# Four-layer hybrid decoder with gated linear attention, Griffin and Mamba blocks

A Trainium2 kernel in Tile, and a series of changes to it. Each change is traced through the code, then its result is given.

Weights stream through `wraw` by DMA from the sync queue, are split into high and low `F32R` halves, and feed `mm3`, which forms each product from three matmuls into a PSUM bank. In `mamba`, eight calls of `group(g)` take six projected tiles each (group 0 takes four of them from `g0`); `sink` handles a tile and then calls `step(6 * g + m)`. Every group leaves a five-stage generator `ssd` in `slots`, and `step` advances the generators listed for its number, so one group's state-space work is traced between later products. The fifth stage writes a sum of squares to `ssqs[g // 4][:, g % 4, lo:]`; `rstd` converts a half in place, `normed` writes the normalised tiles to `mh[0]` (`X`) or `mh[1]` (`Z`), and `bouta` and `boutb` read these. Dependences follow the order in which the code is traced, with `issue_after` adding edges, and a pool slot is reused once its tile's readers are done.

## The inputs

The reference program's inputs, by name, type and shape:

~~~text
x: float32 [1, 256, 1024]
w_in: float32 [2, 1024, 2594]
cmp_pos: float32 [2, 2, 32, 64]
cmp_w1: float32 [2, 2, 2048, 64]
cmp_w2: float32 [2, 2, 64, 64]
gla_w_gate2: float32 [2, 16, 192]
gla_b_gate: float32 [2, 192]
gla_norm_g: float32 [2, 384]
pool_w: float32 [2, 4, 64, 64]
pool_scale: float32 [2, 256]
w_out: float32 [2, 1024, 1024]
ln1_g: float32 [2, 1024]
ln1_b: float32 [2, 1024]
w_up: float32 [2, 1024, 4096]
w_down: float32 [2, 4096, 1024]
ln2_g: float32 [2, 1024]
ln2_b: float32 [2, 1024]
meta_tokens_2: float32 [16, 1024]
l0_mix_pre_norm_2: float32 [1024]
l0_mix_post_norm_2: float32 [1024]
l0_w_in_2: float32 [1024, 3328]
l0_lru_conv_w_2: float32 [4, 1024]
l0_lru_conv_b_2: float32 [1024]
l0_lru_w_a_2: float32 [8, 128, 128]
l0_lru_b_a_2: float32 [1024]
l0_lru_w_x_2: float32 [8, 128, 128]
l0_lru_b_x_2: float32 [1024]
l0_lru_lambda_2: float32 [1024]
l0_attn_sinks_2: float32 [16]
l0_w_out_2: float32 [2048, 1024]
l0_ffn_pre_norm_2: float32 [1024]
l0_ffn_post_norm_2: float32 [1024]
l0_ffn_w_up_2: float32 [1024, 5632]
l0_ffn_conv_w_2: float32 [3, 5632]
l0_ffn_conv_b_2: float32 [5632]
l0_ffn_w_down_2: float32 [2816, 1024]
l1_mix_pre_norm_2: float32 [1024]
l1_mix_post_norm_2: float32 [1024]
l1_w_in_2: float32 [1024, 6176]
l1_ssm_conv_w_2: float32 [4, 4096]
l1_ssm_conv_b_2: float32 [4096]
l1_dt_bias_2: float32 [32]
l1_a_log_2: float32 [32]
l1_d_skip_2: float32 [32]
l1_gate_norm_2: float32 [2048]
l1_w_out_2: float32 [2048, 1024]
l1_ffn_pre_norm_2: float32 [1024]
l1_ffn_post_norm_2: float32 [1024]
l1_ffn_w_up_2: float32 [1024, 5632]
l1_ffn_conv_w_2: float32 [3, 5632]
l1_ffn_conv_b_2: float32 [5632]
l1_ffn_w_down_2: float32 [2816, 1024]
~~~

## The kernel

This version passes the check below. Parts that the changes do not touch are left out, as marked.

~~~python
from contextlib import ExitStack
import numpy as np
import concourse.bass as bass
import concourse.tile as tile
from concourse import mybir
F32 = mybir.dt.float32
F32R = mybir.dt.float32r
U32 = mybir.dt.uint32
AF = mybir.ActivationFunctionType
OP = mybir.AluOpType
AX = mybir.AxisListType
PSUM = bass.MemoryType.PSUM
L = 2
D = 1024
T1 = 256
NEG = -1.0e30
ALPHA = float(4.0 ** 0.25)
LN_EPS = 1e-5
WARM = 12
EPS = 1e-6
def _fm_chunks(w, per):
    k, m = w.shape
    n = m // (128 * per)
    a = w.reshape(k // 128, 128, n, per, 128)
    return np.ascontiguousarray(a.transpose(2, 1, 3, 0, 4)).reshape(n, 128, -1)
def _row_chunks(w, nk):
    k, m = w.shape
    a = w.reshape(k // (128 * nk), nk, 128, m)
    return np.ascontiguousarray(a.transpose(0, 2, 1, 3)).reshape(k // (128 * nk), 128, -1)
def _cols(v):
    return np.ascontiguousarray(np.asarray(v).reshape(-1, 128).T)
OFF = np.cumsum([0, 384, 768, 18, 192, 192, 384, 16, 384, 256])
# ... lines 33 to 46 left out
TM, FMC = _w_in_groups()
TMC = [len(g) for g in TM]
# ... lines 49 to 114 left out
def view(ap, off, dims):
    return bass.AP(tensor=ap.tensor, offset=ap.offset + off, ap=[list(ap.ap[0])] + [list(d) for d in dims])
def weights(a):
    def all_(name, piece=1024):
        for i in range(a[name].shape[0]):
            yield name, i, piece
# ... lines 121 to 149 left out
class Kern:
    def __init__(self, ctx, tc, a, vecs, nvec):
        self.ctx, self.tc, self.nc, self.a, self.vecs = ctx, tc, tc.nc, a, vecs
        E = ctx.enter_context
        self.const = E(tc.tile_pool(name="const", bufs=1))
        self.wraw = E(tc.tile_pool(name="wraw", bufs=3))
        self.whl = E(tc.tile_pool(name="whl", bufs=5))
        self.pp = E(tc.tile_pool(name="pp", bufs=1, space=PSUM))
# ... lines 158 to 161 left out
    def tables(self, name, behind=None):
        with self.tc.issue_after(behind.ins) if behind else ExitStack():
            self.nc.scalar.preload_act_table_set(name)
    def eps(self, v):
        if v not in self.epst:
            t = self.const.tile([128, 1], F32, name=f"c{len(self.epst)}")
            self.nc.vector.memset(t, v)
            self.epst[v] = t
        return self.epst[v]
    def cload(self, name, pool=None, eng=None):
        ap = self.a[name]
        t = (pool or self.const).tile(list(ap.shape), F32, name=name)
        (eng or self.nc.sync).dma_start(t, ap)
        return t
    def v(self, name, k=0, p=128):
        o = self.vecs[name] + k
        return self.vec[0:p, o:o + 1]
    BANKS = {"mm": 2, "a": 2, "b": 1, "c": 1, "d": 2}
    GEMM = ("mm", "mm", "a", "a", "b", "c")
    def bank(self, tag="d"):
        return self.pp.tile([128, 512], F32, tag=tag, bufs=self.BANKS[tag], name=tag)
    def mbank(self):
        return self.bank("mm")
    def gbank(self):
        self.gi += 1
        return self.bank(self.GEMM[self.gi % len(self.GEMM)])
    def wchunk(self, ap, piece=1024):
        key, out = self.ready
        assert key == (ap.tensor.name, ap.offset, piece), (key, ap.tensor.name, ap.offset, piece)
        self.advance()
        return out
    def fetch(self):
        nxt = next(self.order, None)
        if nxt:
            name, i, piece = nxt
            ap = self.a[name][i]
            n = ap.shape[-1]
            raw = self.wraw.tile([128, 2048], F32, tag="raw", name="raw")
            self.dma = self.nc.sync.dma_start(raw[:, :n], ap)
            self.raws.append(((ap.tensor.name, ap.offset, piece), raw, n, piece))
    def advance(self):
# ... lines 203 to 207 left out
        for s in range(0, n, piece):
            h = self.whl.tile([128, 1024], F32R, tag="wh", name="wh")[:, :piece]
            l = self.whl.tile([128, 1024], F32R, tag="wl", name="wl")[:, :piece]
# ... lines 211 to 215 left out
    def warm(self, n, x, behind=None):
        with self.tc.issue_after(behind.ins) if behind else ExitStack():
            d = self.bank()
            for _ in range(n):
                self.nc.tensor.matmul(d[:, 0:128], lhsT=x, rhs=x, start=True, stop=True)
    def mm3(self, out, lh, ll, rh, rl, first, last, **kw):
        mm = self.nc.tensor.matmul
        mm(out, lhsT=lh, rhs=rh, start=first, stop=False, **kw)
        mm(out, lhsT=lh, rhs=rl, start=False, stop=False, **kw)
        self.pe = mm(out, lhsT=ll, rhs=rh, start=False, stop=last, **kw)
    def split(self, xh, xl, x):
        self.nc.scalar.activation(xh, x, AF.Copy)
        self.nc.vector.tensor_tensor(xl, x, xh, op=OP.subtract)
    def layernorm(self, pool, h, g, b, xh, xl, after=None, nd=7):
        nc = self.nc
        V, A = nc.vector, nc.scalar
        nt = lambda name: pool.tile([128, 272], F32, name=name, tag=name, bufs=1)[:, :256]
        z0 = nt("z0")
        csb = pool.tile([128, 272], F32R, name="c", tag="u", bufs=2)[:, :256]
        acc = pool.tile([128, 512], F32, name="acc2", tag="acc2", bufs=1)
        state = {}
        def first(k, y):
            if k == 0:
                V.scalar_tensor_tensor(z0, h[:, 0], ALPHA, y, op0=OP.mult, op1=OP.add)
                cp = self.bank()
                nc.tensor.matmul(cp[:, :256], lhsT=self.ones, rhs=z0, start=True, stop=True)
                A.activation(csb, cp[:, :256], AF.Copy, scale=1.0 / 128)
                V.tensor_tensor(h[:, 0], z0, csb, op=OP.subtract)
            else:
                V.scalar_tensor_tensor(h[:, k], h[:, k], ALPHA, y, op0=OP.mult, op1=OP.add)
        def shift(o):
            nc.tensor.matmul(o, lhsT=self.minus, rhs=csb, start=False, stop=True)
        def add(k, y):
            V.tensor_tensor(h[:, k], y, h[:, k], op=OP.add)
        def stats(k):
            sq = pool.tile([128, 272], F32, name="sq", tag="sq", bufs=3)[:, :256]
# ... lines 252 to 294 left out
    def first_block(self, h, after, late):
        with ExitStack() as c:
            E, tc = c.enter_context, self.tc
            self.c1 = E(tc.tile_pool(name="c1", bufs=1))
            xh, xl = (x[:, :, 0:256] for x in self.X)
            nc = self.nc
            z = self.c1.tile([128, 6, 128], F32, name="azero")
# ... lines 302 to 309 left out
            self.vec = self.c1.tile([128, self.nvec[0]], F32, name="vec1")
            nc.sync.dma_start(self.vec, self.a["vec1"])
            self.k1 = k
            def consts(*names):
                for n in names:
                    k[n] = self.cload(n, self.c1)
            self.minus = self.c1.tile([128, 128], F32R, name="minus")
            nc.scalar.activation(self.minus, self.ident, AF.Copy, scale=-1.0)
            self.consts = [lambda: consts("rope", "rst", "icnt"), lambda: consts("ones64", "nmask", "gmask"), late]
            self.S = self.c1.tile([64, 3, 3, 128], F32, name="S")
            nc.gpsimd.memset(self.S, 0.0)
            self.upad = self.c1.tile([128, 2, 272], F32, name="upad")
            nc.gpsimd.memset(self.upad, 0.0)
            for l in range(L):
                with ExitStack() as c2:
                    self.p1 = c2.enter_context(tc.tile_pool(name="p1", bufs=1))
                    self.w1 = c2.enter_context(tc.tile_pool(name="w1", bufs=2))
                    self.mix1(l, h, xh, xl)
                with ExitStack() as c2:
                    self.p1 = c2.enter_context(tc.tile_pool(name="p1f", bufs=1))
                    self.w1 = c2.enter_context(tc.tile_pool(name="w1f", bufs=2))
                    self.ffn1(l, h, xh, xl, after)
    def mix1(self, l, h, xh, xl):
# ... lines 333 to 335 left out
        V, A = nc.vector, nc.scalar
        sm = p1.tile([128, 64 + 64 + 256 + 192], F32, name="sml", tag="sml", bufs=1)
        (nc.scalar if l else nc.sync).dma_start(sm, a[f"sm{l}"])
        cw1 = p1.tile([128, 2, 16, 64], F32, name="cw1", tag="cw1", bufs=1)
# ... lines 340 to 342 left out
        def stage(i):
            if l == 0:
                with self.tc.issue_after(self.dma.ins):
                    self.consts[i]()
                    if i == 1:
                        cw(nc.sync)
        w2, pos, pw, wg2 = sm[:, 0:64], sm[:, 64:128], sm[:, 128:384], sm[0:16, 384:576]
        def tok(n, evac):
            C = TMC[n]
# ... lines 352 to 368 left out
        def fm(n, evac):
            (wh, wl), = self.wchunk(a[f"winf{l}"][n])
            ps = self.mbank()[:, :256]
            for k in range(8):
                s = slice(k * 128, k * 128 + 128)
                self.mm3(ps, wh[:, s], wl[:, s], xh[:, k], xl[:, k], k == 0, k == 7)
            evac(ps)
        def rope(x):
            tab = k1["rope"]
            ra = w1.tile([128, 2, 6, 16], F32, name="ra", tag="ra", bufs=1)
            rb = w1.tile([128, 2, 6, 16], F32, name="rb", tag="rb", bufs=1)
# ... lines 380 to 386 left out
        def to_T(dst, src):
            for j in range(3):
                b = self.bank()
                for t in range(2):
                    tr(b[:, t * 128:t * 128 + 128], src[:, t, 2 * j:2 * j + 2].rearrange("p a b -> p (a b)"))
                A.activation(dst[:, j], b[:, :256], AF.Copy)
        mh = p1.tile([128, 8, 256], F32R, name="mh", tag="mh")
        ml = p1.tile([128, 8, 256], F32R, name="ml", tag="ml")
        qsb = p1.tile([128, 2, 6, 64], F32, name="qsb", tag="tb")
        gsb = p1.tile([128, 2, 34], F32, name="gsb", tag="gsb")
        qT = p1.tile([128, 3, 256], F32, name="qT", tag="qT")
        def ev_q(t, ps):
            A.activation(qsb[:, t].rearrange("p a b -> p (a b)"), ps[:, :384], AF.Copy)
            V.tensor_copy(gsb[:, t], ps[:, 384:418])
        tok(1, ev_q)
        stage(0)
        glT = p1.tile([16, 256], F32, name="glT", tag="glT")
# ... lines 404 to 407 left out
        gq = p1.tile([64, 3, 256], F32, name="gq", tag="gq")
        gk = p1.tile([64, 3, 256], F32, name="gk", tag="gk")
        for p in range(3):
            def ev(ps, p=p):
                A.activation(gq[:, p], ps[0:64], AF.Copy)
                A.activation(gk[:, p], ps[64:128], AF.Copy)
            fm(1 + p, ev)
        stage(1)
        G = self.gla_front(l, gq, gk, glT, wg2)
        rope(qsb)
        to_T(qT, qsb)
        sg = p1.tile([128, 2, 18], F32, name="sg", tag="sg")
# ... lines 420 to 422 left out
        pl = p1.tile([128, 2, 256], F32, name="pl", tag="pl")
        ic = k1["icnt"].rearrange("p (a b) -> p a b", a=2)
        for p in range(2):
            u = up[:, p]
            fm(7 + p, lambda ps, u=u: A.activation(u[:, 16:], ps, AF.Copy))
            s2, s4, s8 = (w1.tile([128, 512], F32, name="P", tag="P", bufs=3) for _ in range(3))
# ... lines 429 to 442 left out
            t = w1.tile([128, 256], F32, name="pm", tag="og")
# ... lines 444 to 446 left out
        ksb = p1.tile([128, 2, 6, 64], F32, name="ksb", tag="gos")
        tok(0, lambda t, ps: A.activation(ksb[:, t].rearrange("p a b -> p (a b)"), ps[:, :384], AF.Copy))
        rope(ksb)
        kT = p1.tile([128, 3, 256], F32, name="kT", tag="kT")
        to_T(kT, ksb)
        vcT = p1.tile([128, 256], F32, name="vcT", tag="vcT")
        fm(0, lambda ps: A.activation(vcT, ps, AF.Copy))
        tb = [p1.tile([128, 16, 2, 15], F32, name=f"tb{j}", tag=f"tb{j}") for j in range(2)]
# ... lines 455 to 466 left out
        hx = w1.tile([128, 30], F32, name="hx", tag="hx")
        hu = w1.tile([128, 30], F32, name="hu", tag="hu")
# ... lines 469 to 482 left out
        kc = p1.tile([128, 15], F32, name="kc", tag="kc")
        vc = p1.tile([15, 128], F32, name="vc", tag="vc")
        A.activation(kc, cb[:, 0:15], AF.Copy)
        A.activation(vc, vb[0:15, 0:128], AF.Copy)
        vsb = p1.tile([128, 2, 256], F32, name="vsb", tag="vsb")
        tok(2, lambda t, ps: A.activation(vsb[:, t], ps[:, :256], AF.Copy))
        gv = p1.tile([128, 2, 384], F32, name="gv", tag="tb")
        tok(3, lambda t, ps: A.activation(gv[:, t], ps[:, :384], AF.Copy))
        gos = p1.tile([128, 3, 256], F32, name="gos", tag="gos")
        self.gla_back(l, G, gv, gos)
        self.nsa(l, qT, kT, kc, vsb, vc, sg, mh, ml)
        big = p1.tile([128, 2048], F32, name="big", tag="cw1")
        gs = big[:, 0:768].rearrange("p (a t) -> p a t", a=3)
        for p in range(3):
            og = w1.tile([128, 256], F32, name="og", tag="og")
# ... lines 498 to 504 left out
        def last(m, o):
            add(m, o)
            stats(m)
# ... lines 508 to 524 left out
    def ffn1(self, l, h, xh, xl, after):
        nc, a, p1, w1 = self.nc, self.a, self.p1, self.w1
        V, A = nc.vector, nc.scalar
        hh = p1.tile([128, 32, 256], F32R, name="hh", tag="hh")
        hl = p1.tile([128, 32, 256], F32R, name="hl", tag="hl")
        def relu2(m, o):
            r = w1.tile([128, 256], F32, name="r", tag="r")
            v = w1.tile([128, 256], F32, name="v", tag="v")
            A.activation(r, o, AF.Relu)
            V.tensor_tensor(v, r, r, op=OP.mult)
            self.split(hh[:, m], hl[:, m], v)
# ... lines 536 to 562 left out
    def sigm_from_neg(self, out, nx):
        A = self.nc.scalar
        A.activation(out, nx, AF.Exp)
        A.activation(out, out, AF.Ln, bias=1.0)
        A.activation(out, out, AF.Exp, scale=-1.0)
    def nsa(self, l, qT, kT, kc, vsb, vc, sg, mh, ml):
# ... lines 569 to 572 left out
        for t in range(2):
            W = 128 * (t + 1)
            q = slice(t * 128, t * 128 + 128)
            P = w1.tile([128, 6, 15], F32, name="pc", tag="pc")
# ... lines 577 to 583 left out
            m = w1.tile([128, 6], F32, name="cm", tag="cm")
# ... lines 585 to 594 left out
            for g in range(2):
# ... lines 596 to 598 left out
                cT = w1.tile([15, 384], F32, name="cT", tag="cT", bufs=1)
# ... lines 600 to 602 left out
            for h in range(3):
                for g in range(2):
# ... lines 605 to 607 left out
                    P = w1.tile([128, 512], F32, name="P", tag="P", bufs=3)
                    m = w1.tile([128, 2], F32, name="m2", tag="m2", bufs=4)
                    sm = w1.tile([128, 2], F32, name="s2", tag="s2", bufs=4)
# ... lines 611 to 625 left out
                    PT = w1.tile([128, 512], F32, name="PT", tag="PT", bufs=2)
# ... lines 627 to 634 left out
    def gla_front(self, l, gq, gk, glT, wg2):
        nc, p1, w1, k1 = self.nc, self.p1, self.w1, self.k1
        mm, V, A = nc.tensor.matmul, nc.vector, nc.scalar
        x = p1.tile([64, 3, 256], F32, name="gx", tag="ta")
        y = p1.tile([64, 3, 256], F32, name="gy", tag="gy")
        e = p1.tile([64, 3, 256], F32, name="ge", tag="ge")
        kt = p1.tile([128, 2, 192], F32, name="gkt", tag="gkt")
        dc = p1.tile([64, 3, 4], F32, name="dc", tag="dc")
# ... lines 643 to 669 left out
    def gla_back(self, l, G, gv, gos):
# ... lines 671 to 673 left out
        S = self.S
# ... lines 675 to 689 left out
        for t in range(2):
# ... lines 691 to 712 left out
            sq = w1.tile([128, 3, 128], F32, name="gsq", tag="gsq", bufs=1)
# ... lines 714 to 722 left out
NF = 22
SLOPES = [float(2.0 ** (-8.0 * (i + 1) / 16)) for i in range(16)]
def prep2(i, add, vec):
# ... lines 726 to 772 left out
    vec("dtb", np.tile(g("l1_dt_bias"), 4)[:, None])
    vec("alog", np.tile(g("l1_a_log"), 4)[:, None])
# ... lines 775 to 799 left out
class Kern2(Kern):
    def run(self, out):
        nc, a, tc = self.nc, self.a, self.tc
        E = self.ctx.enter_context
        st = E(tc.tile_pool(name="st", bufs=1))
        self.nrm = E(tc.tile_pool(name="nrm", bufs=1))
        h = st.tile([128, 8, T2], F32, name="h")
        self.X = [st.tile([128, 8, T2], F32R, name=n) for n in ("xh", "xl")]
# ... lines 808 to 816 left out
        v2 = st.tile([128, self.nvec[1]], F32, name="vec2")
        def late():
            nc.sync.dma_start(h[:, :, 0:16], a["metaT"].rearrange("p (k t) -> p k t", k=8))
            nc.sync.dma_start(v2, a["vec2"])
# ... lines 821 to 824 left out
        self.yn = E(tc.tile_pool(name="p2", bufs=1)).tile([128, 8, T2], F32, name="yn")
        wv = lambda name: lambda k: self.v(name, k)
        for l in range(2):
# ... lines 828 to 830 left out
            with ExitStack() as c2:
                self.p1 = c2.enter_context(tc.tile_pool(name=f"mx{l}", bufs=1))
                self.w1 = c2.enter_context(tc.tile_pool(name=f"mw{l}", bufs=2))
# ... lines 834 to 839 left out
            with ExitStack() as c2:
                self.p1 = c2.enter_context(tc.tile_pool(name=f"ff{l}", bufs=1))
                self.w1 = c2.enter_context(tc.tile_pool(name=f"fw{l}", bufs=2))
# ... lines 843 to 848 left out
    def rms_rstd(self, sqs, n, N, warm=False):
# ... lines 850 to 855 left out
        rs = self.nrm.tile([128, T2], F32, name="rs", tag="rs", bufs=1)[:, :N]
# ... lines 857 to 859 left out
    def sumsq(self, state, k, x, N):
        nc = self.nc
        sq = self.nrm.tile([128, T2], F32, name="sq", tag="sq", bufs=3)[:, :N]
# ... lines 863 to 865 left out
        elif k < 7:
            acc = state["a"] if k > 1 else self.nrm.tile([128, T2], F32, name="acc", tag="acc", bufs=1)[:, :N]
# ... lines 868 to 871 left out
    def prenorm(self, h, w, lo):
        nc = self.nc
        N = T2 - lo
        state = {}
        def after(k):
            x = h[:, k, lo:]
            nc.scalar.activation(self.X[0][:, k, lo:], x, AF.Copy, scale=w(k))
            nc.vector.scalar_tensor_tensor(self.X[1][:, k, lo:], x, w(k), self.X[0][:, k, lo:], op0=OP.mult, op1=OP.subtract)
            self.sumsq(state, k, x, N)
        return after, lambda: self.rms_rstd(state["s"], D, N)
    def normalized(self, h, w, rs, lo, z, ks=range(8)):
        N = T2 - lo
        for k in ks:
            u = self.nrm.tile([128, T2], F32, name="u", tag="u", bufs=2)[:, :N]
            self.nc.vector.scalar_tensor_tensor(u, h[:, k, lo:], self.v(w, k), rs, op0=OP.mult, op1=OP.mult)
            self.split(z[0][:, k, lo:], z[1][:, k, lo:], u)
    def scaled(self, o, rs):
        N = o.shape[-1]
        t = self.w1.tile([128, T2], F32, name="so", tag="so", bufs=2)[:, :N]
        self.nc.vector.tensor_tensor(t, o, rs, op=OP.mult)
        return t
    def postnorm(self, h, w, lo):
        nc = self.nc
        N = T2 - lo
        y = self.yn
        state = {}
        def feed(k, ps, first=True, last=True):
            if first:
                if last:
                    self.sumsq(state, k, ps, N)
                nc.scalar.activation(y[:, k, :N], ps, AF.Copy, scale=self.v(w, k) if last else 1.0)
            else:
                state["w"] = True
                nc.vector.tensor_tensor(y[:, k, :N], ps, y[:, k, :N], op=OP.add)
                self.sumsq(state, k, y[:, k, :N], N)
        def finish(after):
            rs = self.rms_rstd(state["s"], D, N, True)
            for k in range(8):
                if "w" in state:
                    nc.vector.scalar_tensor_tensor(y[:, k, :N], y[:, k, :N], self.v(w, k), rs, op0=OP.mult, op1=OP.mult)
                else:
                    nc.vector.tensor_tensor(y[:, k, :N], y[:, k, :N], rs, op=OP.mult)
                nc.vector.tensor_tensor(h[:, k, lo:], h[:, k, lo:], y[:, k, :N], op=OP.add)
                after(k)
        return feed, finish
    def gemm_k(self, chunks, M, x, banks):
        nk = 8 // chunks.shape[0]
        for k in range(8):
            if k % nk == 0:
                pcs = self.wchunk(chunks[k // nk], 1024 if M == 512 else M)
            per = pcs[0][0].shape[-1] // M
            wh, wl = pcs[(k % nk) // per]
            for m, ps in enumerate(banks):
                s = slice((k % per) * M + m * 128, (k % per) * M + m * 128 + 128)
                self.mm3(ps, wh[:, s], wl[:, s], x[0][:, k], x[1][:, k], k == 0, k == 7)
    def ffn2(self, l, h, rs, lo, lo2, feed):
        nc, a, p1, w1 = self.nc, self.a, self.p1, self.w1
        V, A = nc.vector, nc.scalar
        N, N2 = T2 - lo, T2 - lo2
        sh = N - N2
        X = [x[:, :, lo:] for x in self.X]
        z = [p1.tile([128, 8, T2], F32R, name=f"fz{i}") for i in range(2)]
        Z = [x[:, :, lo:] for x in z]
        self.tables("gelu_apprx_tanh_and_others", self.last)
        hh = p1.tile([128, NF, T2], F32R, name="hh2", tag="hh2")
        hl = p1.tile([128, NF, T2], F32R, name="hl2", tag="hl2")
        def conv(o, t):
            y = w1.tile([128, T2], F32, name="cv", tag="cv", bufs=4)[:, :N2]
            A.activation(y, o[:, sh:], AF.Identity, scale=self.v(f"fcw2{l}", t), bias=self.v(f"fcb{l}", t))
            for j in (1, 2):
                z = max(0, j - sh)
                if j == 1:
                    y1 = w1.tile([128, T2], F32, name="cv1", tag="cv1", bufs=2)[:, :N]
# ... lines 945 to 950 left out
        def gated(j, og, ou):
            g = conv(og, j)
            u = conv(ou, NF + j)
            self.last = A.activation(g, g, AF.Gelu_apprx_tanh)
            V.tensor_tensor(u, g, u, op=OP.mult)
            self.split(hh[:, j, :N2], hl[:, j, :N2], u)
# ... lines 957 to 960 left out
        NU = 13
# ... lines 962 to 975 left out
        for m in range(8):
            o = self.gbank()[:, :N2]
            A_ = [(p, list(range(i * 8, i * 8 + 8))) for i, p in enumerate(self.wchunk(a[f"fdna{l}"][m]))] if m % 2 == 0 else []
            if m % 2 == 0:
                bp = self.wchunk(a[f"fdnb{l}"][m // 2], 768)
            B_ = [(bp[m % 2], list(range(16, 22)))]
            if m % 2:
                A_ = [(p, list(range(i * 8, i * 8 + 8))) for i, p in enumerate(self.wchunk(a[f"fdna{l}"][m]))]
# ... lines 984 to 991 left out
    def gemm8(self, chunks, xh, xl, N, sink, bank=None):
        m = 0
        for c in range(chunks.shape[0]):
            for wh, wl in self.wchunk(chunks[c]):
                o = (bank or self.mbank)()[:, :N]
                for k in range(8):
                    s = slice(k * 128, k * 128 + 128)
                    self.mm3(o, wh[:, s], wl[:, s], xh[:, k], xl[:, k], k == 0, k == 7)
                sink(m, o)
                m += 1
    def conv4(self, y, o, pre, t):
        self.nc.scalar.activation(y, o, AF.Identity, scale=self.v(f"{pre}cw3", t), bias=self.v(f"{pre}cb", t))
        for j in (1, 2, 3):
            self.nc.vector.scalar_tensor_tensor(y[:, j:], o[:, :T2 - j], self.v(f"{pre}cw{3 - j}", t), y[:, j:],
                                                op0=OP.mult, op1=OP.add)
    def softplus(self, x, tmp):
        nc = self.nc
        V, A = nc.vector, nc.scalar
# ... lines 1010 to 1018 left out
    def griffin(self, h, rs, feed):
        nc, a, p1, w1 = self.nc, self.a, self.p1, self.w1
        V, A, mm = nc.vector, nc.scalar, nc.tensor.matmul
        X = self.X
        Z = [p1.tile([128, 8, T2], F32R, name=f"az{i}") for i in range(2)]
# ... lines 1024 to 1026 left out
        gt = p1.tile([128, 8, T2], F32, name="lgt")
        xc = p1.tile([128, 8, T2], F32, name="lxc", tag="lxc")
        tr = p1.tile([128, 8, T2], F32, name="ltr", tag="ltr")
        tt = p1.tile([128, 8, T2], F32, name="ltt")
# ... lines 1031 to 1038 left out
        sp = p1.tile([128, 8], F32, name="lsp")
        o = self.vecs["lam"]
        V.tensor_scalar(sp, self.vec[:, o:o + 8], -1.0, None, op0=OP.mult)
        last = self.softplus(sp, p1.tile([128, 4, 8], F32, name="lst"))
        V.tensor_scalar(sp, sp, -4.0, None, op0=OP.mult)
        hb_ = p1.tile([128, 16], F32, name="lhb")
        o = self.vecs["lba"]
        V.tensor_scalar(hb_, self.vec[:, o:o + 16], 0.5, None, op0=OP.mult)
        ns = p1.tile([128, 18], F32, name="lns")
# ... lines 1048 to 1053 left out
        def lru_gates(k):
            ti = w1.tile([128, T2], F32, name="lti", tag="ll1", bufs=3)
            for j, dst in ((0, tr[:, k]), (1, ti)):
                g = self.bank()[:, :T2]
                w = lw[:, (k * 2 + j) * 128:(k * 2 + j) * 128 + 128]
                mm(g, lhsT=w, rhs=xc[:, k], start=True, stop=True)
                A.activation(dst, g, AF.Tanh, scale=0.5, bias=hb_[:, j * 8 + k:j * 8 + k + 1])
            V.scalar_tensor_tensor(xc[:, k], ti, 1.0, xc[:, k], op0=OP.add, op1=OP.mult)
            return A.activation(tt[:, k], tr[:, k], AF.Tanh, scale=sp[:, k:k + 1], bias=sp[:, k:k + 1])
        def lru(k):
            l1 = w1.tile([128, T2], F32, name="ll1", tag="ll1", bufs=3)
# ... lines 1065 to 1073 left out
        def ev_x(m, o):
            self.conv4(xc[:, m], o, "l", m)
            self.last = lru_gates(m)
        self.gemm8(a["ain"][2:6], *Z, T2, ev_x, self.gbank)
        kT = p1.tile([128, T2], F32, name="akT")
        vT = p1.tile([128, T2], F32, name="avT")
        qT = p1.tile([128, 8, T2], F32, name="aqT")
        vA = p1.tile([128, 2, 128], F32, name="avA")
        vM = p1.tile([16, 128], F32, name="avM")
# ... lines 1083 to 1104 left out
        yb = [p1.tile([128, 8, T2], F32R, name=f"yb{i}", tag=t) for i, t in enumerate(("lxc", "ltr"))]
        qM = p1.tile([128, 8, 16], F32, name="aqM")
# ... lines 1107 to 1118 left out
        def scores(P, sc, b, m):
            V.tensor_tensor_reduce(P, sc, b, scale=-0.125, scalar=3.0e38, op0=OP.add, op1=OP.min, accum_out=m)
        def attend(blk, kv, hb):
            W = 272 if blk else 144
# ... lines 1123 to 1126 left out
            P = w1.tile([128, 4, T2], F32, name="aP", tag="aP")[:, :, :W]
            m = w1.tile([128, 3, 4], F32, name="am", tag="am")
# ... lines 1129 to 1137 left out
            PT = w1.tile([128, 4, 2, 128], F32, name="aPT", tag="aPT", bufs=1)
            PM = w1.tile([16, 512], F32, name="aPM", tag="aPM")
# ... lines 1140 to 1162 left out
        def attend_meta(kv):
# ... lines 1164 to 1166 left out
            P = w1.tile([128, 1, 16], F32, name="aPq", tag="aPq")
            m = w1.tile([128, 3, 4], F32, name="am", tag="am")
# ... lines 1169 to 1173 left out
            PM = w1.tile([16, 512], F32, name="aPM", tag="aPM")
            A.activation(PM[:, 0:128], pt[0:16, 0:128], AF.Copy)
            o = self.bank("c")
            mm(o[kp, 0:128], lhsT=vM[:, kp], rhs=PM[:, 0:128], start=True, stop=True)
            ov = o[kp, 0:128].rearrange("p (a t) -> p a t", a=8)
            self.split(yb[0][kp, :, 0:16], yb[1][kp, :, 0:16], ov)
        with self.tc.issue_after(self.last.ins):
            for hb in range(2):
                for blk in (1, 0):
                    for kv in range(2):
                        attend(blk, kv, hb)
            for kv in range(2):
                attend_meta(kv)
        self.gemm8(a["aouta"], *X, T2, lambda m, o: feed(m, o, True, False))
        self.gemm8(a["aoutb"], *yb, T2, lambda m, o: feed(m, o, False, True))
    def mamba(self, h, rs, feed):
        nc, a, p1, w1 = self.nc, self.a, self.p1, self.w1
        V, A, mm, tr = nc.vector, nc.scalar, nc.tensor.matmul, nc.tensor.transpose
        X = self.X
        Z = [p1.tile([128, 8, T2], F32R, name=f"sz{i}") for i in range(2)]
        lo = 14
        cut = lambda z: [x[:, :, lo:] for x in z]
        dram = self.ctx.enter_context(self.tc.tile_pool(name="scr", bufs=1, space=bass.MemoryType.DRAM))
        tri = self.cload("stri", p1)
        rst = self.cload("srst", p1)
        mh = [X, Z]
        g0 = [self.bank(t)[:, :T2] for t in ("b", "a", "a", "c", "mm")]
        self.gemm_k(a["bina"], 640, X, g0)
        na = p1.tile([128, 1], F32, name="sna")
        A.activation(na, self.v("alog"), AF.Exp)
        V.tensor_scalar(na, na, -1.0, None, op0=OP.mult)
        dt = p1.tile([128, T2], F32, name="sdt")
        V.tensor_tensor(dt, g0[0], rs, op=OP.mult)
        A.activation(dt, dt, AF.Identity, bias=self.v("dtb"))
        self.last = self.softplus(dt, w1.tile([128, 4, T2], F32, name="sst_", tag="scsb"))
        da = p1.tile([128, T2], F32, name="sda")
        cs = p1.tile([128, T2], F32, name="scs")
        V.tensor_scalar(da, dt, na, None, op0=OP.mult)
        V.tensor_tensor_scan(cs, rst, da, 0.0, op0=OP.mult, op1=OP.add)
        csd = dram.tile([32, T2], F32, name="csd")
        nc.sync.dma_start(csd, cs[0:32])
        lc = p1.tile([32, 2], F32, name="slc")
        V.tensor_copy(lc, view(cs[0:32], 15, [[128, 2]]))
        lcd = dram.tile([32, 2], F32, name="lcd")
        nc.sync.dma_start(lcd, lc)
        V.tensor_copy(cs[32:64], dt[32:64])
        cT = p1.tile([128, 2, 64], F32, name="scT")
        c0 = p1.tile([16, 64], F32, name="sc0")
        b = self.bank("b")
        for c in range(2):
            tr(b[:, c * 64:c * 64 + 64], cs[0:64, 16 + 128 * c:144 + 128 * c], self.ident[0:64, 0:64])
        tr(b[0:16, 128:192], cs[0:64, 0:16], self.ident[0:64, 0:64])
        A.activation(cT.rearrange("p a b -> p (a b)"), b[:, 0:128], AF.Copy)
        A.activation(c0, b[0:16, 128:192], AF.Copy)
        bc = lambda h, n, p, inner: bass.AP(tensor=csd.tensor, offset=csd.offset + h * T2, ap=[[0, p]] + inner)
        last = p1.tile([128, 32, 2], F32, name="slast")
        nc.sync.dma_start(last.rearrange("p a b -> p (a b)"), bass.AP(tensor=lcd.tensor, offset=lcd.offset, ap=[[0, 128], [1, 64]]))
        w0 = p1.tile([16, 32], F32, name="sw0")
        wc = p1.tile([128, 32], F32, name="swc")
        dec = p1.tile([128, 32], F32, name="sdec")
        V.tensor_tensor(w0, last[0:16, :, 0], c0[:, 0:32], op=OP.subtract)
        V.tensor_tensor(wc, last[:, :, 1], cT[:, 0, 0:32], op=OP.subtract)
        def conv_silu(dst, o, t):
            y = w1.tile([128, T2], F32, name="scv", tag="scv", bufs=3)
            self.conv4(y, o, "s", t)
            silu(dst, y)
        def silu(dst, x):
            with self.tc.issue_after(self.last.ins):
                self.silus.append(A.activation(dst, x, AF.Silu))
        ssqs = [p1.tile([128, 4, T2], F32, name=f"sssq{i}") for i in range(2)]
        yall = [self.yn, p1.tile([128, 8, T2], F32, name="syb")]
        def mdbank():
            self.gi += 1
            return self.bank("mm" if self.gi % 2 else "d")
        def ends():
            A.activation(w0, w0, AF.Exp)
            A.activation(wc, wc, AF.Exp)
            A.activation(dec, last[:, :, 1], AF.Exp)
            V.tensor_tensor(w0, w0, c0[:, 32:64], op=OP.mult)
            V.tensor_tensor(wc, wc, cT[:, 0, 32:64], op=OP.mult)
        def decays(g):
            csb = w1.tile([128, 4, T2], F32, name="scsb", tag="scsb")
            nc.sync.dma_start(csb, bc(4 * g, 4, 128, [[1, 4 * T2]]))
            e2 = w1.tile([128, 2, T2], F32, name="se2", tag="se2")
            for e in range(2):
                nc.sync.dma_start(e2[e * 64:e * 64 + 64], bc(4 * g + e, 2, 64, [[2 * T2, 2], [1, T2]]))
            with self.tc.issue_after(self.last.ins if g == 1 else self.silus[-1].ins):
                if g != 1:
                    self.tables("natural_log_exp_and_others")
                if g == 6:
                    rstd(0)
                if g == 0:
                    ends()
                A.activation(e2, e2, AF.Exp)
                W = w1.tile([128, 2, 4, 128], F32, name="sW", tag="sW")
                W0 = w1.tile([16, 4, 16], F32, name="sW0", tag="sW0")
                for c in range(2):
                    for i in range(4):
                        A.activation(W[:, c, i], csb[:, i, 16 + 128 * c:144 + 128 * c], AF.Relu, scale=-1.0,
                                     bias=cT[:, c, 4 * g + i:4 * g + i + 1])
                V.tensor_tensor(W0, csb[0:16, :, 0:16], view(c0, 4 * g, [[1, 4], [0, 16]]), op=OP.subtract)
                V.tensor_scalar(W0, W0, 0.0, None, op0=OP.min)
                A.activation(W, W, AF.Exp, scale=-1.0)
                self.last = A.activation(W0, W0, AF.Exp)
            if g:
                self.tables("silu_and_others", self.last)
            self.decay.append((W, W0, e2))
        NORM = range(4, 12)
        def group(g):
            u = X if g < 2 else Z
            yb = yall[g // 4][:, (g % 4) * 2:(g % 4) * 2 + 2]
            B = w1.tile([128, T2], F32, name="sB", tag="sB")
            C = w1.tile([128, T2], F32, name="sC", tag="sC")
            x = w1.tile([128, 2, T2], F32, name="sx", tag="sx")
            zz = w1.tile([128, 2, T2], F32, name="szz", tag="szz")
            def sink(m, o):
                if g < 2:
                    o = self.scaled(o, rs[:, T2 - o.shape[-1]:])
                if m == 0:
                    conv_silu(B, o, 16 + g)
                elif m == 1:
                    conv_silu(C, o, 24 + g)
                elif m < 4:
                    conv_silu(x[:, m - 2], o, 2 * g + m - 2)
                else:
                    silu(zz[:, m - 4, lo:], o)
                if g * 6 + m in NORM:
                    self.normalized(h, "mix_pre_norm1", rs, 0, Z, (NORM.index(g * 6 + m),))
                step(6 * g + m)
            if g > 1:
                decays(g)
            if g:
                self.gemm8(a["bin"][3 * g - 2:3 * g], *u, T2, sink, mdbank)
                self.gemm8(a["bin"][3 * g:3 * g + 1], *cut(u), T2 - lo, lambda m, o: sink(4 + m, o), mdbank)
            else:
                for m in range(4):
                    sink(m, g0[m + 1])
                self.gemm8(a["bin"][0:1], *cut(u), T2 - lo, lambda m, o: sink(4 + m, o), mdbank)
                decays(0)
                decays(1)
            stages = ssd(g, B, C, x, zz, yb, *self.decay.pop(0))
            for n in STEPS if g < 7 else LAST:
                slots.setdefault(6 * g + 6 + n, []).append(stages)
        LAST = (0, 1, 2, 3, 4)
        STEPS = (0, 1, 3, 5, 6)
        slots = {}
        def step(n):
            with self.tc.issue_after(self.pe.ins):
                for stages in slots.get(n, ()):
                    next(stages, None)
        def ssd(g, B, C, x, zz, yb, W, W0, e2):
            cb = self.bank("b")
            for c in range(2):
                s = slice(16 + 128 * c, 144 + 128 * c)
                mm(cb[:, c * 128:c * 128 + 128], lhsT=B[:, s], rhs=C[:, s], start=True, stop=True)
            mm(cb[0:16, 256:272], lhsT=B[:, 0:16], rhs=C[:, 0:16], start=True, stop=True)
            cm = w1.tile([128, 272], F32, name="scm", tag="scm", bufs=1)
            V.tensor_tensor(cm[:, 0:256].rearrange("p (c l) -> p c l", c=2), cb[:, 0:256].rearrange("p (c l) -> p c l", c=2),
                            view(tri, 0, [[0, 2], [1, 128]]), op=OP.mult)
            V.tensor_tensor(cm[0:16, 256:272], cb[0:16, 256:272], tri[0:16, 0:16], op=OP.mult)
            V.tensor_tensor(W, W, view(cm, 0, [[128, 2], [0, 4], [1, 128]]), op=OP.mult)
            V.tensor_tensor(W0, W0, view(cm[0:16], 256, [[0, 4], [1, 16]]), op=OP.mult)
            yield
            xt = self.bank("a")
            for c in range(2):
                for j in range(2):
                    tr(xt[:, c * 256 + j * 128:c * 256 + j * 128 + 128], x[:, j, 16 + 128 * c:144 + 128 * c], self.ident)
            xd = w1.tile([128, 2, 4, 64], F32, name="sxd", tag="sxd")
            xw = w1.tile([128, 4, 64], F32, name="sxw", tag="sxw")
            x4 = xt.rearrange("p (c h d) -> p c h d", c=2, h=4)
            V.tensor_tensor(xd, x4, view(cT, 32 + 4 * g, [[64, 2], [1, 4], [0, 64]]), op=OP.mult)
            V.tensor_tensor(xw, x4[:, 0], view(wc, 4 * g, [[1, 4], [0, 64]]), op=OP.mult)
            xt0 = self.bank("a")
            for j in range(2):
                tr(xt0[0:16, j * 128:j * 128 + 128], x[:, j, 0:16], self.ident)
            tr(xt0[0:16, 256:384], B[:, 0:16], self.ident)
            tr(xt0[:, 384:512], B[:, 16:144], self.ident)
            xd0 = w1.tile([16, 4, 64], F32, name="sxd0", tag="sxd0", bufs=1)
            xw0 = w1.tile([16, 4, 64], F32, name="sxw0", tag="sxw0", bufs=1)
            x04 = xt0[0:16, 0:256].rearrange("p (h d) -> p h d", h=4)
            V.tensor_tensor(xd0, x04, view(c0, 32 + 4 * g, [[1, 4], [0, 64]]), op=OP.mult)
            V.tensor_tensor(xw0, x04, view(w0, 4 * g, [[1, 4], [0, 64]]), op=OP.mult)
            bt = w1.tile([128, 256], F32, name="sbt", tag="sbt", bufs=1)
            A.activation(bt[0:16, 0:128], xt0[0:16, 256:384], AF.Copy)
            A.activation(bt[:, 128:256], xt0[:, 384:512], AF.Copy)
            yield
            st = self.bank("c")
            pv = w1.tile([128, 2, 4, 64], F32, name="spv", tag="spv")
            mm(st[:, 0:256], lhsT=bt[0:16, 0:128], rhs=xw0.rearrange("p h d -> p (h d)"), start=True, stop=True)
            mm(st[:, 256:512], lhsT=bt[:, 128:256], rhs=xw.rearrange("p h d -> p (h d)"), start=True, stop=True)
            s4 = st.rearrange("p (c h d) -> p c h d", c=2, h=4)
            A.activation(pv[:, 0], s4[:, 0], AF.Copy)
            V.tensor_tensor(pv[:, 1], pv[:, 0], view(dec, 4 * g, [[1, 4], [0, 64]]), op=OP.mult)
            V.tensor_tensor(pv[:, 1], pv[:, 1], s4[:, 1], op=OP.add)
            yield
            yo = self.bank("a")
            for q in range(2):
                for c in range(2):
                    mm(yo[:, q * 256 + c * 128:q * 256 + c * 128 + 128],
                       lhsT=pv[:, c, 2 * q:2 * q + 2].rearrange("p h d -> p (h d)"),
                       rhs=C[:, 16 + 128 * c:144 + 128 * c], start=True, stop=True)
            yd = self.bank("a")
            for q in range(2):
                for c in range(2):
                    for e in range(2):
                        mm(yd[e * 64:e * 64 + 64, q * 256 + c * 128:q * 256 + c * 128 + 128],
                           lhsT=xd[:, c, 2 * q + e], rhs=W[:, c, 2 * q + e], start=True, stop=True)
            y0 = self.bank("c")
            for q in range(2):
                for e in range(2):
                    mm(y0[e * 64:e * 64 + 64, q * 16:q * 16 + 16], lhsT=xd0[:, 2 * q + e], rhs=W0[:, 2 * q + e],
                       start=True, stop=True)
            A.activation(yb[:, :, 0:16], y0[:, 0:32].rearrange("p (q l) -> p q l", q=2), AF.Copy)
            v2 = lambda t: t.rearrange("p (q l) -> p q l", q=2)
            V.tensor_tensor(yb[:, :, 16:], v2(yo), e2[:, :, 16:], op=OP.mult)
            V.tensor_tensor(yb[:, :, 16:], yb[:, :, 16:], v2(yd), op=OP.add)
            for j in range(2):
                V.scalar_tensor_tensor(yb[:, j, lo:], x[:, j, lo:], self.v("dsk", 2 * g + j), yb[:, j, lo:],
                                       op0=OP.mult, op1=OP.add)
            V.tensor_tensor(yb[:, :, lo:], yb[:, :, lo:], zz[:, :, lo:], op=OP.mult)
            sq = [self.nrm.tile([128, T2], F32, name="sq", tag="sq", bufs=3) for _ in range(2)]
            for j in range(2):
                A.activation(sq[j][:, lo:], yb[:, j, lo:], AF.Square)
            yield
            ss = self.bank("b")[:, lo:T2]
            for j in range(2):
                mm(ss, lhsT=self.ones, rhs=sq[j][:, lo:], start=j == 0, stop=j == 1)
            A.activation(ssqs[g // 4][:, g % 4, lo:], ss, AF.Copy)
        def rstd(half):
            ssq = ssqs[half][:, :, lo:]
            A.activation(ssq, ssq, AF.Ln, scale=1.0 / 256, bias=self.eps(EPS))
            A.activation(ssq, ssq, AF.Exp, scale=-0.5)
        def normed(half, k):
            y = yall[half][:, k, lo:]
            V.scalar_tensor_tensor(y, y, self.v("gnorm", half * 8 + k), ssqs[half][:, k // 2, lo:], op0=OP.mult, op1=OP.mult)
            self.split(*(x[:, k, lo:] for x in mh[half]), y)
        def outa(m, o):
            feed(m, o, True, False)
            step(48 + m)
            if m == LAST[-1]:
                self.tables("natural_log_exp_and_others", self.silus[-1])
                rstd(1)
                for k in range(8):
                    normed(1, k)
        self.silus, self.decay = [], []
        self.tables("silu_and_others", self.last)
        for g in range(8):
            group(g)
            if g > 5:
                for k in range(4 * g - 24, 4 * g - 20):
                    normed(0, k)
        self.gemm8(a["bouta"], *cut(mh[0]), T2 - lo, outa)
        self.gemm8(a["boutb"], *cut(mh[1]), T2 - lo, lambda m, o: feed(m, o, False, True))
def _pack(i):
    arrays, vecs, nvec = {}, {}, []
    def add(name, v):
        arrays[name] = np.ascontiguousarray(v, dtype=np.float32)
    for prep, consts, name in ((prep1, consts1, "vec1"), (prep2, consts2, "vec2")):
        parts, n = [], [0]
        def vec(name, v):
            vecs[name] = n[0]
            parts.append(np.asarray(v))
            n[0] += v.shape[1]
        prep(i, add, vec)
        consts(add)
        add(name, np.concatenate(parts, 1))
        nvec.append(n[0])
    return arrays, vecs, nvec
def body(ctx, tc, a, vecs, nvec, out):
    nc = tc.nc
    Kern2(ctx, tc, a, vecs, nvec).run(out)
def kernel(**inputs):
    import concourse.bacc as bacc
    from concourse.bass_utils import run_bass_kernel_spmd
    inputs = {k: np.asarray(v) for k, v in inputs.items()}
    arrays, vecs, nvec = _pack(inputs)
    nc = bacc.Bacc("TRN2", target_bir_lowering=False, num_devices=1)
    a = {k: nc.dram_tensor(k, v.shape, F32, kind="ExternalInput").ap() for k, v in arrays.items()}
    out = nc.dram_tensor("out", (8, 128, T1), F32, kind="ExternalOutput").ap()
    with tile.TileContext(nc) as tc, ExitStack() as ctx:
        body(ctx, tc, a, vecs, nvec, out)
    r = run_bass_kernel_spmd(nc, [arrays], core_ids=[0])
    o = r.results[0]["out"]
    return np.ascontiguousarray(o.transpose(2, 0, 1)).reshape(1, T1, D)
~~~

## The check

Each version is built for the chip and then run in the instruction-level simulator with its race detector on. The run must end, and the outputs must be finite and agree with the reference within bounds. A version can fail by a data race (a PSUM bank conflict among them), a semaphore race, a deadlock, NaN or inf, wrong values, a read of memory that it has not written, or a refusal by the build. The simulator fills memory that was never written with NaN and refuses most reads of bytes that still belong to an earlier tile. Tile gives a tile its slot at its first write; tiles of one tag take their slots in the order in which the code first writes them, while other ready work may be reordered; a deadlock over slots is found when the kernel is built.

## Change 1, to the kernel above

~~~diff
--- before.py
+++ after.py
@@ -1410,7 +1410,7 @@
         def outa(m, o):
             feed(m, o, True, False)
             step(48 + m)
-            if m == LAST[-1]:
+            if m == STEPS[-1]:
                 self.tables("natural_log_exp_and_others", self.silus[-1])
                 rstd(1)
                 for k in range(8):
~~~

The step of `outa` that loads the exp/ln table set and runs `rstd(1)` and the eight `normed(1, k)` calls moves from `m == 4` to `m == 6`. Two things are to be checked: whether all four slices of `ssqs[1]` are written before `rstd(1)` reads them, and whether every `normed(1, k)` has filled its part of `mh[1]` before the `boutb` product reads it.

Group 7 enters `slots` through `LAST = (0, 1, 2, 3, 4)`, so its five `ssd` stages fall on steps 48 to 52. Groups 4, 5 and 6 use `STEPS = (0, 1, 3, 5, 6)` and end on steps 36, 42 and 48. The fifth stage writes `ssqs[g // 4][:, g % 4, lo:]`. `STEPS[-1]` is 6 and `outa` calls `step(48 + m)` before its test, so `rstd(1)` is traced behind step 54. All four slices of `ssqs[1]` are written by step 52, and the `Ln` depends on those writes.

`mh` is `[X, Z]`. `normed(1, k)` reads `yall[1]`, last filled by group 7's fourth stage on step 51, and splits the result into `Z[:, k]`. The projections of `group(7)` read `Z` before that, and `bouta` reads `X`, so its tile m = 7 is not disturbed. With D = 1024 there are eight tiles, m = 0 to 7, so m == 6 is met once and runs k = 0 to 7. `boutb` is traced after the whole `bouta` call, so it reads eight filled slices.

Verdict: it passes the check.

Result: the version passed the check.

## Change 2, on top of change 1

~~~diff
--- before.py
+++ after.py
@@ -1312,10 +1312,9 @@
                 decays(0)
                 decays(1)
             stages = ssd(g, B, C, x, zz, yb, *self.decay.pop(0))
-            for n in STEPS if g < 7 else LAST:
+            for n in STEPS:
                 slots.setdefault(6 * g + 6 + n, []).append(stages)
-        LAST = (0, 1, 2, 3, 4)
-        STEPS = (0, 1, 3, 5, 6)
+        STEPS = (0, 1, 3, 4, 5)
         slots = {}
         def step(n):
             with self.tc.issue_after(self.pe.ins):
~~~

Every group now takes the one schedule `STEPS = (0, 1, 3, 4, 5)`, `LAST` is gone, and `outa` runs `rstd(1)` at `m == 5`. Two things are to be checked: whether the single-buffered banks "b" and "c" are free when each `ssd` stage first writes them, and whether group 7's final stage has written `ssqs[1]` before `rstd(1)` runs.

The offsets put group g on steps 6g+6, 6g+7, 6g+9, 6g+10 and 6g+11, and group g+1 starts on 6g+12, so no step holds two groups. Bank "b" goes to `cb` in stage one, read into `cm` before the `yield`, and to `ss` in stage five, copied to `ssqs` in that stage. Bank "c" goes to `st`, read into `pv`, and one step later to `y0`, copied into `yb`. Earlier, "b" held `g0[0]`, read for `dt`, then the transposes copied to `cT` and `c0`; "c" held `g0[3]`, read by the sink with m = 2, ahead of step 9. Each holder's readers are traced before the next holder's first write, so both single slots come free.

Group 7 lies on steps 48, 49, 51, 52 and 53; groups 4, 5 and 6 ended on 35, 41 and 47. `outa` at m = 5 runs `step(53)`, which writes `ssqs[1][:, 3, lo:]`, and then meets `m == STEPS[-1]`. `rstd(1)` therefore reads four written slices, and the eight `normed(1, k)` precede `boutb`.

Verdict: it passes the check.

Result: the version passed the check.

## Change 3, on top of change 2

~~~diff
--- before.py
+++ after.py
@@ -1260,7 +1260,7 @@
             with self.tc.issue_after(self.last.ins if g == 1 else self.silus[-1].ins):
                 if g != 1:
                     self.tables("natural_log_exp_and_others")
-                if g == 6:
+                if g == 5:
                     rstd(0)
                 if g == 0:
                     ends()
@@ -1314,7 +1314,7 @@
             stages = ssd(g, B, C, x, zz, yb, *self.decay.pop(0))
             for n in STEPS:
                 slots.setdefault(6 * g + 6 + n, []).append(stages)
-        STEPS = (0, 1, 3, 4, 5)
+        STEPS = (0, 1, 3, 5, 7)
         slots = {}
         def step(n):
             with self.tc.issue_after(self.pe.ins):
@@ -1418,8 +1418,8 @@
         self.tables("silu_and_others", self.last)
         for g in range(8):
             group(g)
-            if g > 5:
-                for k in range(4 * g - 24, 4 * g - 20):
+            if g > 4:
+                for k in ((0, 1), (2, 3, 4), (5, 6, 7))[g - 5]:
                     normed(0, k)
         self.gemm8(a["bouta"], *cut(mh[0]), T2 - lo, outa)
         self.gemm8(a["boutb"], *cut(mh[1]), T2 - lo, lambda m, o: feed(m, o, False, True))
~~~

`STEPS` becomes `(0, 1, 3, 5, 7)`, `rstd(0)` moves to `decays(5)`, and the `normed(0, k)` calls are spread after groups 5, 6 and 7. Two things are to be checked: whether group 3's last stage has written `ssqs[0]` when `rstd(0)` reads it, and whether `ssd` stages of neighbouring groups sharing a step take banks and `bufs=1` tiles in a releasable order.

`STEPS` ends in 7, so group 3 has steps 24, 25, 27, 29 and 31. `group(5)` calls `decays(g)` before its first `gemm8`, and steps 30 to 35 come from the `sink` of group 5's products. `rstd(0)` is thus traced with step 29 as the last one done. Groups 0, 1 and 2 ended on 13, 19 and 25, but slice 3 of `ssqs[0]` is written by the fifth stage on step 31. The `Ln` reads `ssqs[0][:, :, lo:]`, all four slices, and slice 3 has no writer yet: its bytes are still those of an earlier tile, and the read is refused. Step 31 would also leave a raw sum there for `normed(0, 6)` and `normed(0, 7)`, but the `Ln` comes first.

Group g's fifth stage shares step 6g+13 with group g+1's second and stands first in the list. It takes "b", whose holder `cb` was read within step 6g+12. The second stage takes "a" and `sxd0`, last read for `y0` on step 6g+11. That order is releasable; the unwritten slice decides.

Verdict: it reads memory that it has not written, or goes out of bounds.

Result: the version read memory that it had not written, or went out of bounds.

~~~text
RuntimeError: Attempt to read data for sbuf tensor sssq0_12807 (id: 1513) accessed memory that's potentially conflicting with
  - hh2_10060 (line 936, 
~~~

## Change 4, on top of change 2

~~~diff
--- before.py
+++ after.py
@@ -1260,7 +1260,7 @@
             with self.tc.issue_after(self.last.ins if g == 1 else self.silus[-1].ins):
                 if g != 1:
                     self.tables("natural_log_exp_and_others")
-                if g == 6:
+                if g == 5:
                     rstd(0)
                 if g == 0:
                     ends()
@@ -1418,8 +1418,8 @@
         self.tables("silu_and_others", self.last)
         for g in range(8):
             group(g)
-            if g > 5:
-                for k in range(4 * g - 24, 4 * g - 20):
+            if g > 4:
+                for k in ((0, 1), (2, 3, 4), (5, 6, 7))[g - 5]:
                     normed(0, k)
         self.gemm8(a["bouta"], *cut(mh[0]), T2 - lo, outa)
         self.gemm8(a["boutb"], *cut(mh[1]), T2 - lo, lambda m, o: feed(m, o, False, True))
~~~

`rstd(0)` moves from `decays(6)` to `decays(5)`, and the `normed(0, k)` calls are spread two, three and three after groups 5, 6 and 7. Two things are to be checked: whether no later group still reads `X` when `normed(0, k)` overwrites it as `mh[0]`, and whether all four slices of `ssqs[0]` are written before `rstd(0)` is issued in `decays(5)`.

`u = X if g < 2 else Z` makes groups 0 and 1 the readers of `X`, together with the `gemm_k` that fills `g0`. `Z` is filled by `normalized` on steps 4 to 11, from `NORM = range(4, 12)`, before group 2 reads it. The first `normed(0, k)` is traced after `group(5)`, that is after step 35, so its write to `X` comes behind every projection that read it. The tuples (0, 1), (2, 3, 4) and (5, 6, 7) name each k once, and all eight precede `bouta`. They also precede the `feed` calls in `outa`, which overwrite `yn`, the tile behind `yall[0]`.

Group 3 has steps 24, 25, 27, 28 and 29, and step 29 is m = 5 of group 4. Groups 0, 1 and 2 ended on 11, 17 and 23. `group(5)` calls `decays(5)` after group 4 has returned and before step 30, so the `Ln` of `rstd(0)` reads four written slices. Its in-place `Exp` is traced before `normed(0, 0)` reads slice `k // 2`, and groups 4 to 7 write `ssqs[1]`.

Verdict: it passes the check.

Result: the version passed the check.

## Change 5, on top of change 1

~~~diff
--- before.py
+++ after.py
@@ -1419,8 +1419,8 @@
         self.tables("silu_and_others", self.last)
         for g in range(8):
             group(g)
-            if g > 5:
-                for k in range(4 * g - 24, 4 * g - 20):
+            if g > 4:
+                for k in ((0, 1), (2, 3, 4), (5, 6, 7))[g - 5]:
                     normed(0, k)
         self.gemm8(a["bouta"], *cut(mh[0]), T2 - lo, outa)
         self.gemm8(a["boutb"], *cut(mh[1]), T2 - lo, lambda m, o: feed(m, o, False, True))
~~~

The eight `normed(0, k)` calls, formerly four after each of groups 6 and 7, are now issued two, three and three after groups 5, 6 and 7. Two things are to be checked: whether `rstd(0)` has converted `ssqs[0]` before each `normed(0, k)` reads it, and whether each `k` is normalised exactly once before `bouta` reads `mh[0]`.

`rstd(0)` stands under `if g == 6:` in `decays`, and `group(6)` calls `decays(6)` at its head. The main loop now enters its `normed` branch at `g > 4`, so `normed(0, 0)` and `normed(0, 1)` are traced after `group(5)` and before `group(6)`. Both read `ssqs[0][:, 0, lo:]`, because `k // 2` is 0. Group 0's fifth stage wrote that slice on step 12 as a copy of `ss`, the product of `self.ones` with the two squared tiles: a raw sum, which `rstd` would scale by `1.0 / 256`, offset by `EPS` and raise to the power -0.5. The reads precede the in-place `Ln` in the trace, so the write-after-read dependence keeps them ahead of it. Tiles 0 and 1 of `yall[0]` are multiplied by the sum of squares instead of the reciprocal root.

The tuples (0, 1), (2, 3, 4) and (5, 6, 7) name each k once before `bouta`, so the two tiles are not normalised again. k = 2 to 7 come after `decays(6)` and are right. `bouta` contracts over all eight tiles of `mh[0]`, so finite but wrong data reaches every output tile.

Verdict: it gives wrong values.

Result: the version gave wrong values.

~~~text
output 0 (1, 256, 1024): relative error 5.635e-01 (under 2e-2 is asked for); farthest at (0, 120, 863): -2.606518507003784 for 3.4977667331695557
~~~
